# A change to a kernel

A Trainium2 kernel in raw Bass. Each change is traced through the code before it is run; then its result is given, and at the end why.

## The inputs

From the reference program:

~~~python
D_MODEL = 1024
BATCH = 1
SEQ = 512
DEPTH = 2
N_MIXERS = 2
EPS = 1e-6
SSM_EXPAND = 2
SSM_D_INNER = SSM_EXPAND * D_MODEL
SSM_HEAD_DIM = 64
SSM_HEADS = SSM_D_INNER // SSM_HEAD_DIM
SSM_GROUPS = 8
SSM_HEADS_PER_GROUP = SSM_HEADS // SSM_GROUPS
SSM_STATE = 128
SSM_CONV = 4
SSM_CHUNK = 128
SSM_BC_DIM = SSM_GROUPS * SSM_STATE
SSM_CONV_DIM = SSM_D_INNER + 2 * SSM_BC_DIM
SSM_IN_DIM = SSM_D_INNER + SSM_CONV_DIM + SSM_HEADS
ATT_HEAD_DIM = 64
ATT_Q_HEADS = D_MODEL // ATT_HEAD_DIM
ATT_KV_HEADS = 4
ATT_GQA = ATT_Q_HEADS // ATT_KV_HEADS
ATT_WIDTH = ATT_Q_HEADS * ATT_HEAD_DIM
ATT_KV_WIDTH = ATT_KV_HEADS * ATT_HEAD_DIM
ATT_IN_DIM = 2 * ATT_WIDTH + 2 * ATT_KV_WIDTH
WINDOW = 128
ATT_BLOCK = 128
ROPE_THETA = 500000.0
ROPE_DIM = ATT_HEAD_DIM // 4
N_SSM_LAYERS = (DEPTH + 1) // 2
N_ATT_LAYERS = DEPTH // 2
N_META = 16
BLOCK_Q = 128
ROPE_THETA_2 = 10000.0
RMS_EPS = 1e-6
DA_HEADS = 8
DA_HEAD_DIM = 64
DSA_HEADS = 16
DSA_HEAD_DIM = 64
IDX_HEADS = 8
def setup_inputs(seed=0):
    out = dict(first_inputs(seed))
    for name, value in second_inputs(seed + 1).items():
        if name != "x":
            out[name + "_2"] = value
    return out
def setup_inputs(seed=0):
    import zlib
    import numpy as np
    out = dict(_drawn_inputs(seed))
    spreads = {}
    factors = {'att_sinks': 5.256,
     'da_norm_2': 3.997,
     'da_lambda_q1_2': 8.0,
     'da_lambda_k1_2': 3.408,
     'da_lambda_q2_2': 2.951,
     'da_subln_2': 5.237,
     'dsa_norm_2': 6.074,
     'dsa_idx_k_norm_2': 8.0,
     'ffn_norm_2': 4.202,
     'ffn_conv_b_2': 4.296}
    for name, (base, spread) in spreads.items():
        noise = np.random.default_rng([zlib.crc32(name.encode()), seed]).standard_normal(out[name].shape)
        drawn = base * np.exp(spread * noise) if base else spread * noise
        out[name] = __import__('jax').numpy.asarray(drawn.astype(out[name].dtype))
    for name, factor in factors.items():
        out[name] = (out[name] * factor).astype(out[name].dtype)
    return out
~~~

## The kernel

This version passes the check below. Parts that the changes do not touch are left out, as marked.

~~~python
import concourse.bass as bass
from concourse import mybir
from contextlib import ExitStack
import numpy as np
F32 = mybir.dt.float32
F32R = mybir.dt.float32r
BF16 = mybir.dt.bfloat16
I32 = mybir.dt.int32
ACT = mybir.ActivationFunctionType
ALU = mybir.AluOpType
AX = mybir.AxisListType
P = 128
DM = 1024
KT = DM // P
SEQ = 512
# ... lines 16 to 21 left out
GROUPS = 8
CHUNKS = SEQ // P
SSM_HEADS = 32
RPG = SSM_HEADS // GROUPS
KV = 4
# ... lines 27 to 36 left out
def constants():
# ... lines 38 to 41 left out
    for m in range(P):
# ... lines 43 to 45 left out
        elif d < 16:
# ... lines 47 to 52 left out
    before = np.where(np.arange(P)[None] > np.arange(P)[:, None], 0, NEG).astype(np.float32)
# ... lines 54 to 68 left out
    def mark(self, ins):
        ins.then_inc(self.sem, 1)
        self.k += 1
    def settle(self, eng):
        eng.wait_ge(self.sem, self.base + self.k)
    def end(self):
        self.per = self.per or self.k
        assert self.per == self.k
# ... lines 77 to 83 stand in the diff
        if u >= self.units:
            i, u = i + 1, u - self.units
        return None if isinstance(i, int) and i >= self.iterations else (i, u)
class Core:
    def __init__(self, nc, a, out, ctx):
        self.nc, self.a, self.out, self.ctx = nc, a, out, ctx
        sb = self.sb
        self.SLOTS = 6
# ... lines 92 to 123 left out
        names = ("high", "low", "squared", "accumulated", "summed", "rstd_steps", "post_steps", "normalised")
# ... lines 125 to 138 left out
    def part(self, st, u, low):
        at = (2 * (u % st.depth) + low) * st.kt * P
        return self.parts[:, at:at + st.kt * P]
    def load(self, sp, st, i, u, refill=False):
        if refill:
            sp.wait_ge(self.w_low, st.first + st.units * (i - 1) + u + 1)
# ... lines 145 to 148 left out
    def start_stream(self, st):
        st.base = list(self.loads)
        st.first = self.split
        self.split += st.units * st.iterations
        for u in range(st.units):
            self.loads[u] += 16 * st.dmas * st.iterations
    def stream(self, sp, st, nxt):
        if st.iterations > 1:
            with sp.Fori(1, st.iterations) as i:
                for u in range(st.units):
                    self.load(sp, st, i, u, refill=True)
        if nxt is not None:
            sp.wait_ge(self.w_low, st.first + st.units * st.iterations)
            for u in range(nxt.units):
                self.load(sp, nxt, 0, u)
    def high(self, act, st, at):
        if at is None:
            return
        i, u = at
        act.wait_ge(self.loaded[u], st.base[u] + 16 * st.dmas * (i + 1))
        self.nc.scalar.activation(self.part(st, u, 0), self.slot(u, st.kt), ACT.Copy).then_inc(self.w_high, 1)
    def low(self, pool, st, at):
        if at is None:
            return
        i, u = at
        pool.wait_ge(self.w_high, st.first + st.units * i + u + 1)
        self.nc.gpsimd.tensor_tensor(self.part(st, u, 1), self.slot(u, st.kt), self.part(st, u, 0).bitcast(F32), ALU.subtract).then_inc(self.w_low, 1)
    def low_on_vector(self, dve, st, at):
        if at is None:
            return
        i, u = at
        dve.wait_ge(self.w_high, st.first + st.units * i + u + 1)
        self.nc.vector.tensor_tensor(self.part(st, u, 1), self.slot(u, st.kt), self.part(st, u, 0).bitcast(F32), ALU.subtract).then_inc(self.w_low, 1)
    def split_ready(self, pe, st, i, u):
        pe.wait_ge(self.w_low, st.first + st.units * i + u + 1)
    def high_first(self, act, st):
        for u in range(st.depth):
            self.high(act, st, (0, u))
    def low_all(self, pool, st):
        with pool.Fori(0, st.iterations) as i:
            for u in range(st.units):
                self.low(pool, st, (i, u))
    def product(self, st, u, out, x, start=True, stop=True, before=None, tiles=None):
# ... lines 192 to 202 left out
class Spread:
    def __init__(self, k, kt, x, high, low):
        self.k, self.kt, self.x, self.high, self.low = k, kt, x, high, low
        self.base = dict(k.ncount)
        k.ncount["high"] += kt
        k.ncount["low"] += kt
    def act(self, act, f):
        k = self.k
        k.nc.scalar.activation(self.high(f), self.x(f), ACT.Copy).then_inc(k.nsem["high"], 1)
    def dve(self, dve, f):
        k = self.k
        dve.wait_ge(k.nsem["high"], self.base["high"] + f + 1)
        k.nc.vector.tensor_tensor(self.low(f), self.x(f), self.high(f).bitcast(F32), ALU.subtract).then_inc(k.nsem["low"], 1)
    def ready(self, pe, f):
        pe.wait_ge(self.k.nsem["low"], self.base["low"] + f + 1)
    def parts(self, c, n):
        return lambda f: (self.high(f)[:, c:c + n], self.low(f)[:, c:c + n])
# ... lines 220 to 225 left out
def setup(k, first, tables):
    nc, a, ps = k.nc, k.a, k.ps
    with ExitStack() as ctx:
# ... lines 229 to 265 left out
        with nc.Block() as block:
            @block.sync
            def _(sp):
                sp.dma_start(k.cst[:, 0:P], const[:, 0:P]).then_inc(s_ident, 16)
                for j, c in enumerate((0, DM // 2)):
                    sp.dma_start(xin[:, :, c:c + DM // 2], a["x"][0, :, c:c + DM // 2].rearrange("(t p) d -> p t d", p=P)).then_inc(s_x[j], 16)
                sp.dma_start(meta[:], a["meta_tokens_2"]).then_inc(s_x[1], 16)
                for dst, src in rows:
                    sp.dma_start(dst, src).then_inc(s_row, 16)
                sp.dma_start(k.cst[:, P:], const[:, P:]).then_inc(s_cst, 16)
                for u in range(first.units):
                    k.load(sp, first, 0, u)
            @block.gpsimd
            def _(pool):
                pool.dma_start(k.wdt[:], cols(a["ssm_w_in"][0], 0, KT, 6144, SSM_HEADS)).then_inc(s_small, 16)
                for dst, src in small:
                    pool.dma_start(dst, src).then_inc(s_small, 16)
                pool.dma_start(tables.posi, a["positions"].to_broadcast([P, SEQ])).then_inc(s_small, 16)
                pool.wait_ge(s_small, 16 * (2 + len(small)))
                pool.wait_ge(s_cst, 16)
            @block.tensor
            def _(pe):
                pe.wait_ge(s_ident, 16)
                for f in range(KT):
                    pe.wait_ge(s_x[f // 4], 16 * (f // 4 + 1))
                    wait(pe, s_xfree, f - 3)
                    for t in range(4):
                        m = nc.tensor.transpose(ps[:, f % 4, t * P:(t + 1) * P], xin[:, t, f * P:(f + 1) * P], k.ident)
                    m.then_inc(s_xt, 1)
                for f in range(KT):
                    m = nc.tensor.transpose(ps[:, 4, f * META:(f + 1) * META], meta[:, f * P:(f + 1) * P], k.ident[0:META, 0:META])
                m.then_inc(s_xt, 1)
                pe.wait_ge(s_row, 16 * len(rows))
                for t, n in enumerate(V_ROWS):
                    m = nc.tensor.transpose(ps[:, 5 + t // 3, (t % 3) * P:(t % 3) * P + n], stage[0:n, t, :], k.ident[0:n, 0:n])
                m.then_inc(s_vt, 1)
                pe.wait_ge(s_cst, 16)
            @block.scalar
            def _(act):
                for f in range(KT):
                    act.wait_ge(s_xfree, f + 1)
                    act.wait_ge(ns["accumulated"], f + 1)
                    nc.scalar.activation(k.sq[:, 0:SEQ], k.res[:, f, META:T2], ACT.Square).then_inc(ns["squared"], 1)
# ... lines 309 to 383 left out
class Norm:
# ... lines 385 to 424 left out
    def act(self, act):
        nc, n, at = self.k.nc, self.k.nsem, self.base
        nc.scalar.preload_act_table_set("natural_log_exp_and_others")
        if not self.post:
            self.rms(act, 0, self.T, 6, 1)
            self.high(act)
# ... lines 431 to 438 left out
        self.high(act)
    def high(self, act):
        if self.spread:
            for f in range(self.kt):
                act.wait_ge(self.k.nsem["normalised"], self.base["normalised"] + f + 1)
                self.spread.act(act, f)
# ... lines 445 to 463 left out
class StepSizes:
    def __init__(self, k, dts, ctx):
        self.k, self.dts = k, dts
        self.n = CHUNKS * SSM_HEADS
        self.raw, self.e, self.u, self.r, self.big = (
            k.sb("dt_" + x, [P, CHUNKS, SSM_HEADS], F32, ctx) for x in ("raw", "e", "u", "r", "big"))
# ... lines 470 to 481 left out
    def pe_tokens(self, pe):
        nc, k = self.k.nc, self.k
        pe.wait_ge(self.s_rows, 1)
        for c in range(CHUNKS):
            m = nc.tensor.transpose(k.ps[:, 3, c * SSM_HEADS:(c + 1) * SSM_HEADS], self.rows[:, c * P:(c + 1) * P], k.ident[0:SSM_HEADS, 0:SSM_HEADS])
        m.then_inc(self.s_pe, 1)
    def pe_sums(self, pe):
        nc, k, n = self.k.nc, self.k, self.n
        pe.wait_ge(self.steps.sem, 13)
        for c in range(CHUNKS):
# ... lines 492 to 507 left out
        nc.scalar.activation(self.e[:], self.e[:], ACT.Exp, scale=-1.0).then_inc(self.s_act, 1)
        act.wait_ge(self.steps.sem, 4)
        nc.scalar.activation(self.big[:], self.u[:], ACT.Ln).then_inc(self.s_act, 1)
    def act_decays(self, act):
        nc, dts = self.k.nc, self.dts
        act.wait_ge(self.steps.sem, 15)
        nc.scalar.activation(dts[:, 3, :, :], self.e[:], ACT.Exp).then_inc(self.s_act, 1)
        nc.scalar.activation(dts[:, 4, :, :], self.k.ps[:, 4, 0:self.n].rearrange("p (c h) -> p c h", c=CHUNKS), ACT.Exp).then_inc(self.s_act, 1)
    def dve_split(self, dve):
        dve.wait_ge(self.s_split, 1)
        self.k.nc.vector.tensor_tensor(self.w_lo[:], self.k.wdt[:], self.w_hi[:].bitcast(F32), ALU.subtract).then_inc(self.s_split, 1)
    def dve(self, dve):
        k, n, dts, steps = self.k, self.n, self.dts, self.steps
        raw, e, u, r, big = self.raw, self.e, self.u, self.r, self.big
        def do(ins):
            steps.mark(ins)
            steps.settle(dve)
        def head(q):
            return k.drow[:, q:q + 1, :].to_broadcast([P, CHUNKS, SSM_HEADS])
        v = k.nc.vector
        dve.wait_ge(self.s_pe, 2)
        do(v.tensor_tensor(raw[:], k.ps[:, 3, 0:n].rearrange("p (c h) -> p c h", c=CHUNKS), head(1), ALU.add))
        do(v.tensor_scalar(r[:], raw[:], -1.0, None, ALU.mult))
        do(v.tensor_tensor(e[:], raw[:], r[:], ALU.max))
        dve.wait_ge(self.s_act, 1)
        do(v.tensor_scalar(u[:], e[:], 1.0, None, ALU.add))
        dve.wait_ge(self.s_act, 2)
        do(v.tensor_scalar(u[:], u[:], 1.0, None, ALU.subtract))
        do(v.tensor_scalar(r[:], u[:], 1e-30, None, ALU.max))
        do(v.reciprocal(r[:], r[:]))
        do(v.tensor_tensor(r[:], r[:], big[:], ALU.mult))
        do(v.scalar_tensor_tensor(r[:], u[:], 0.0, r[:], ALU.is_le, ALU.add))
        do(v.tensor_tensor(r[:], r[:], e[:], ALU.mult))
        do(v.scalar_tensor_tensor(dts[:, 2, :, :], raw[:], 0.0, r[:], ALU.max, ALU.add))
        do(v.tensor_copy(u[:], dts[:, 2, :, :]))
        do(v.tensor_tensor(dts[:, 0, :, :], u[:], head(3), ALU.mult))
        dve.wait_ge(self.s_pe, 3)
        pre, tot = (k.ps[:, b, 0:n].rearrange("p (c h) -> p c h", c=CHUNKS) for b in (3, 4))
        do(v.tensor_copy(dts[:, 1, :, :], pre))
        do(v.tensor_tensor(e[:], tot, dts[:, 1, :, :], ALU.subtract))
        dve.wait_ge(self.s_act, 4)
def ssm(k, st, nxt, pre, tables):
    nc, ps = k.nc, k.ps
    v = nc.vector
    with ExitStack() as ctx:
        def sb(n, s, d=F32):
            return k.sb("ssm_" + n, s, d, ctx)
        u, cw, cv, zs = k.wide[:, 16:20, 0:3 + SEQ], sb("conv", [P, 4, SEQ]), sb("xbc", [P, 4, SEQ]), k.wide[:, 20:22, 0:SEQ]
        gs = sb("group", [P, 5 * CHUNKS, RPG])
# ... lines 557 to 559 left out
        bc = sb("prefix", [P, CHUNKS, RPG, P])
        scratch = nc.dram_tensor("prefix_rows", (SSM_HEADS, SEQ), F32, kind="Internal").ap()
        s_stored, s_bc = k.sem("ssm_prefix_stored"), [k.sem(f"ssm_prefix_loaded{c}") for c in range(CHUNKS)]
# ... lines 563 to 567 left out
        dts = sb("dts", [P, 5, CHUNKS, SSM_HEADS])
# ... lines 569 to 572 left out
        k.ncount["accumulated"] += 1 + 2 * GROUPS
        k.ncount["squared"] += 2 * GROUPS
        TR, CB, Y, S = ps[:, 2, :], ps[:, 3, :], (ps[:, 5, :], ps[:, 6, :]), ps[:, 7, :]
        def scal(q, c, r=None):
            return gs[:, q * CHUNKS + c, :] if r is None else gs[:, q * CHUNKS + c, r:r + 1]
        with nc.Block() as block:
            @block.sync
            def _(sp):
# ... lines 581 to 589 left out
                def refills(i, s, again=True):
                    for u in range(st.units):
# ... lines 592 to 598 left out
                with sp.Fori(2, GROUPS) as i:
                    refills(i, i - 1)
                for c in range(CHUNKS):
                    prefix(GROUPS - 1, c)
                sp.wait_ge(k.w_low, st.first + st.units * st.iterations)
                for u in range(nxt.units):
                    k.load(sp, nxt, 0, u)
            @block.tensor
            def _(pe):
# ... lines 608 to 624 left out
                def out(s, c):
# ... lines 626 to 637 left out
                    if c < CHUNKS - 1:
                        wait(pe, sem["bt"], n + 1)
                        wait(pe, sem["xd"], n + 1)
                        m = nc.tensor.matmul(S[:, 0:2 * P], bt[:], xd[:], start=True, stop=True)
                    m.then_inc(sem["y"], 1)
                def step(i, lin=True, scan=True):
                    for p in range(6):
                        if lin:
                            piece(i, p)
                        if not scan and p == 0:
                            dt.pe_raw(pe)
                        if not scan and p == 1:
                            dt.pe_tokens(pe)
                        if not scan and p == 3:
                            dt.pe_sums(pe)
                        if scan:
                            if 1 <= p <= 4:
                                out(i - 1, p - 1)
                            if p <= 3:
                                prep(i - 1, p)
                pre.pe(pe)
                step(0, scan=False)
                step(1)
                with pe.Fori(2, GROUPS) as i:
                    step(i)
                step(GROUPS, lin=False)
            @block.scalar
            def _(act):
                def evict(i, p):
                    act.wait_ge(sem["lin_done"], 6 * i + p + 1)
                    k.high(act, st, st.after(i, p, st.depth))
# ... lines 669 to 685 left out
                def step(i, lin=True, scan=True):
                    if scan:
                        wait(act, sem["gate"], 2 * (i - 1))
                        for q in (2, 3, 0, 1):
                            act.wait_ge(sem["conv"], 4 * (i - 1) + q + 1)
                            nc.scalar.activation(cv[:, q, :], cw[:, q, :], ACT.Silu).then_inc(sem["silu"], 1)
                    for p in range(6):
                        if lin:
                            evict(i, p)
                        if not scan and p == 0:
                            dt.act_rows(act)
                        if not scan and p == 1:
                            dt.act_softplus(act)
                        if not scan and p == 3:
                            dt.act_prefix_rows(act)
                            dt.act_decays(act)
                        if scan and p < 4:
                            chunk(i - 1, p)
                k.high_first(act, st)
                dt.act_split(act)
                pre.act(act)
                tables.act(act)
                step(0, scan=False)
                step(1)
                with act.Fori(2, GROUPS - 1) as i:
                    step(i)
                step(GROUPS - 1)
                step(GROUPS, lin=False)
            @block.gpsimd
            def _(pool):
                def scaled_c(s, c):
                    pool.wait_ge(sem["ebc"], 3 * s + c)
                    wait(pool, sem["y"], 4 * s + c)
                    nc.gpsimd.tensor_tensor(cs[:], ebc[:], cv[:, 3:4, c * P:(c + 1) * P].to_broadcast([P, RPG, P]),
                                            ALU.mult).then_inc(sem["cs"], 1)
                def squares(s):
                    for j in range(2):
                        pool.wait_ge(sem["gate"], 2 * s + j + 1)
                        nc.gpsimd.tensor_tensor(sqg[:], yg[:, j, :], yg[:, j, :], ALU.mult).then_inc(n["squared"], 1)
                        pool.wait_ge(n["squared"], 2 * s + b_sq + j + 1)
# ... lines 726 to 740 stand in the diff
                step(0, scan=False)
                step(1)
                with pool.Fori(2, GROUPS - 1) as i:
                    step(i)
                step(GROUPS - 1)
                step(GROUPS, lin=False)
            @block.vector
            def _(dve):
# ... lines 749 to 785 left out
                def carry(s, c):
                    n, b4 = 4 * s + c, [P, RPG, 64]
                    if c == CHUNKS - 1:
# ... lines 789 to 806 left out
                def step(i, lin=True, scan=True):
                    if scan:
                        steps.begin(i - 1)
                        v.tensor_copy(gs[:], dts[:].rearrange("p q c h -> p (q c) h")[:, :, bass.ds(RPG * (i - 1), RPG)]).then_inc(sem["group"], 1)
                        dve.wait_ge(sem["group"], i + 1)
                    if lin:
                        conv_steps.begin(i)
                    for p in range(4):
                        if scan:
# ... lines 816 to 838 stand in the diff
    hs = halves(T)
    per = st.units // ksplit * len(hs)
    tiles = per // len(hs)
    s_done, s_free, s_half = k.project_done, k.project_free, k.project_half
    b_done, b_half = k.projected, k.halved
    k.projected += per * st.iterations
    k.halved += tiles * st.iterations * (ksplit - 1)
    n = k.nsem
# ... lines 847 to 850 left out
    with nc.Block() as block:
        @block.sync
        def _(sp):
            k.stream(sp, st, nxt)
        @block.tensor
        def _(pe):
            def step(i):
                for u in range(st.units):
                    tile, part = divmod(u, ksplit)
                    k.split_ready(pe, st, i, u)
                    for b, (c, w) in enumerate(hs):
                        q = tile * len(hs) + b
                        if part == 0:
                            wait(pe, s_free, per * i + b_done + q - 1)
                        first = isinstance(i, int) and tile == b == 0
                        xs = spread.parts(c, w)
                        m = k.product(st, u, ps[:, q % (2 * ksplit), 0:w], lambda f: xs(part * st.kt + f), start=part == 0, stop=part == ksplit - 1,
                                      before=(lambda f: spread.ready(pe, part * st.kt + f)) if first else None)
                        if part == ksplit - 1:
                            m.then_inc(s_done, 1)
                        elif b == len(hs) - 1:
                            m.then_inc(s_half, 1)
# ... lines 873 to 875 left out
            with pe.Fori(1, st.iterations) as i:
                step(i)
        @block.scalar
        def _(act):
            def step(i):
                for u in range(st.units):
                    tile, part = divmod(u, ksplit)
                    if part == ksplit - 1:
                        act.wait_ge(s_free, per * i + b_done + (tile + 1) * len(hs))
                    else:
                        act.wait_ge(s_half, tiles * i + b_half + tile + 1)
                    k.high(act, st, st.after(i, u, st.depth))
                    if part == ksplit - 1:
                        nc.scalar.activation(k.sq[:, 0:T], stored(tiles * i + tile), ACT.Square).then_inc(n["squared"], 1)
# ... lines 890 to 896 left out
            if st.iterations > 2:
                with act.Fori(1, st.iterations - 1) as i:
# ... lines 899 to 901 left out
        def _(dve):
            for u in range(st.depth):
                k.low_on_vector(dve, st, (0, u))
# ... lines 905 to 911 left out
            def step(i):
                for t in range(tiles):
                    for part in range(ksplit - 1):
                        k.low_on_vector(dve, st, st.after(i, t * ksplit + part, st.depth))
                    for b, (c, w) in enumerate(hs):
                        q = t * len(hs) + b
                        dve.wait_ge(s_done, per * i + b_done + q + 1)
                        store(tiles * i + t, c, w, ps[:, q % (2 * ksplit), 0:w]).then_inc(s_free, 1)
                    k.low_on_vector(dve, st, st.after(i, t * ksplit + ksplit - 1, st.depth))
                    dve.wait_ge(n["squared"], tiles * i + b_sq + t + 1)
                    nc.vector.tensor_tensor(k.acc[:, 0:T], k.acc[:, 0:T], k.sq[:, 0:T], ALU.add).then_inc(n["accumulated"], 1)
                    dve.wait_ge(n["accumulated"], tiles * i + b_acc + t + 2)
            with dve.Fori(0, st.iterations - 1) as i:
                step(i)
            step(st.iterations - 1)
def swa(k, st, nxt, pre):
    nc, ps = k.nc, k.ps
    v = nc.vector
    with ExitStack() as ctx:
# ... lines 931 to 941 left out
        S = ps[:, 2:4, :].rearrange("p b (x j) -> p (b x) j", x=2)
        PT = ps[:, 4:6, :].rearrange("p b (x j) -> p (b x) j", x=2)
        O = (ps[:, 6, :], ps[:, 7, :])
        order = (0, 2, 3)
        HEAD = (0, 2, 1, 3)
        TURNS = (0, 2, 1, 3)
        with nc.Block() as block:
# ... lines 949 to 957 stand in the diff
                    k.split_ready(pe, st, i, q)
                    wait(pe, sem["lin_free"], 6 * i + q - 1)
                    first = isinstance(i, int) and i == q == 0
                    k.product(st, q, ps[:, q % 2, :], k.hx(0, SEQ), before=(lambda f: pre.ready(pe, f)) if first else None).then_inc(sem["lin_done"], 1)
                def rot(s, q):
                    pe.wait_ge(sem["lin_free"], 6 * s + order[q] + 1)
                    if q == 0:
# ... lines 965 to 1007 left out
                def step(i, lin=True, att=True):
                    s = i - 1
                    for q in range(6):
# ... lines 1011 to 1023 left out
                        if lin:
# ... lines 1025 to 1030 left out
                with pe.Fori(2, KV) as i:
                    step(i)
                step(KV, lin=False)
            @block.scalar
            def _(act):
                def evict(i, q):
                    act.wait_ge(sem["lin_done"], 6 * i + q + 1)
                    k.high(act, st, st.after(i, q, st.depth))
# ... lines 1039 to 1042 left out
                    elif q == 1:
# ... lines 1044 to 1065 left out
                def step(i, lin=True, att=True):
                    s = i - 1
                    for q in range(6):
                        if att:
                            if q == 2:
                                vtok(s)
                                exps(s, 0)
                            if q >= 3:
                                store_pt(s, q - 3)
                                exps(s, q - 2)
                        if lin:
                            evict(i, q)
                    if att:
                        store_pt(s, 3)
# ... lines 1080 to 1083 left out
                with act.Fori(2, KV - 1) as i:
                    step(i)
                step(KV - 1)
                step(KV, lin=False)
            @block.vector
            def _(dve):
# ... lines 1090 to 1092 left out
                def step(s):
                    steps.begin(s)
                    do(v.tensor_copy(nsg[:].rearrange("p (b f) -> p f b", b=2),
                                     k.nsink[:, bass.ds(4 * s, 4)].rearrange("p (f b) -> p f b", b=2)))
                    for q in range(3):
                        dve.wait_ge(sem["lin_free"], 6 * s + order[q] + 1)
                        do(v.tensor_tensor(t1[:], raw[:, q, :], k.cos1[:], ALU.mult))
                        dve.wait_ge(sem["rot"], 3 * s + q + 1)
# ... lines 1101 to 1106 stand in the diff
                        do(v.reduce_max(mx[:], S[:, :, k0:2 * P], AX.X))
                        do(v.scalar_tensor_tensor(nm[:], mx[:], -0.125, nsg[:], ALU.mult, ALU.min))
                        v.tensor_tensor(es[:], nm[:], nsg[:], ALU.subtract).then_inc(sem["nm"], 1)
                        dve.wait_ge(sem["es"], 4 * s + n + 1)
                        do(v.tensor_tensor(rd[:], den[:], es[:], ALU.add))
                        do(v.reciprocal(rd[:], rd[:]))
                        wait(dve, sem["t"], 4 * s + n)
# ... lines 1114 to 1128 stand in the diff
    nc, ps = k.nc, k.ps
    v = nc.vector
    NI = 8
    NP = 6 if diff else 4
    whole, halved = range(KT), (range(KT // 2), range(KT // 2, KT))
    if diff:
        slots = [[(q, whole)] for q in range(6)] + [[]]
    else:
        parts = [(j // 2, halved[j % 2]) for j in range(8)]
        slots = [parts[0:2]] + [parts[j:j + 1] for j in range(2, 8)]
    with ExitStack() as ctx:
        def sb(n, s, d=F32):
            return k.sb(f"{name}_{n}", s, d, ctx)
        raw = k.wide[:, 8:10, :] if diff else k.wide[:, 20:22, :]
        rop, t1, t2 = k.wide[:, 10:12, :], k.wide[:, 12:14, :], k.wide[:, 14, :]
        vT, vt = k.wide[:, 15, :], sb("v", [P, 5, P])
        maps = 1 if diff else 2
# ... lines 1146 to 1148 left out
        osq, lnv, rstd = (k.wide[:, j, :] for j in range(19, 22)) if diff else (None,) * 3
        def head(s):
            return k.wide[:, bass.ds(s, 1), :].rearrange("p a t -> p (a t)")
        sem = {x: k.sem(f"{name}_{x}") for x in (
            "lin_done", "lin_free", "cos", "rot", "rope", "v", "s", "nm", "exp", "pn", "t", "pt", "pv", "o") + (
            ("vtr", "osq", "oss", "rstd", "out", "turn") if diff else ())}
# ... lines 1155 to 1157 left out
        O = ps[:, 7, :] if diff else ps[:, 3, P:3 * P]
        def blocks(n):
            return [(b, *TILES[b]) for b in range(n + 1)]
        with nc.Block() as block:
            @block.sync
            def _(sp):
                sync_first(sp)
                k.stream(sp, st, nxt)
# ... lines 1166 to 1172 stand in the diff
                def piece(i, q, tiles):
                    u, b = divmod(q, 2)
                    if tiles[0] == 0:
                        k.split_ready(pe, st, i, u)
                        wait(pe, sem["lin_free"], NP * i + q - 1)
                    first = pre and isinstance(i, int) and i == q == 0
                    m = k.product(st, u, ps[:, b, 0:HALF], k.hx(b * HALF, HALF), before=(lambda f: pre.ready(pe, f)) if first else None, tiles=tiles)
                    if tiles[-1] == KT - 1:
                        m.then_inc(sem["lin_done"], 1)
                def rot(s, q):
# ... lines 1183 to 1185 left out
                    elif not diff:
# ... lines 1187 to 1196 left out
                def scores(s, n):
# ... lines 1198 to 1201 left out
                    elif n < 4 or diff:
# ... lines 1203 to 1205 left out
                    for lo, hi in ((0, min(N, 512)), (512, N)):
                        if lo >= hi:
                            continue
                        masked = not diff or hi > c
                        at = max(lo, c) if diff else lo
# ... lines 1211 to 1213 left out
                        for x in range(2 if masked else 0):
                            mask = k.maskb[0:nq, P:P + nq] if diff else mb[0:nq, n, lo:hi]
                            m = nc.tensor.matmul(S[0:nq, x, at:hi], k.identb[0:nq, 0:nq], mask, start=False, stop=True)
                    m.then_inc(sem["s"], 1)
                def trans(s, n):
                    _, nq = TILES[n]
                    if n == 0:
                        pe.wait_ge(sem["v"], s + 1)
                        if diff:
# ... lines 1223 to 1225 left out
                    if n < 4 or diff:
                        pe.wait_ge(sem["pn"], 5 * s + n + 1)
                    if n == 4 and diff:
                        pe.sem_inc(sem["turn"], 1)
                    if n == 3 and not diff:
# ... lines 1231 to 1235 left out
                def pv(s, n):
# ... lines 1237 to 1239 left out
                    if n == 2 and not diff:
                        pe.wait_ge(sem["exp"], 10 * s + 8)
                    if n == 3 and not diff:
                        pe.wait_ge(sem["pn"], 5 * s + 5)
                    for b, a, w in blocks(n):
                        for x in range(maps):
                            d = slice(0, P) if diff else slice(64 * x, 64 * x + 64)
# ... lines 1247 to 1254 left out
                def step(i, lin=True, att=True, tail=True):
                    s = i - 1
                    for q in range(6):
                        if lin:
                            for j, tiles in slots[q]:
                                piece(i, j, tiles)
                        if q == 0 and diff:
# ... lines 1262 to 1267 left out
                        if q == 0 and not diff:
# ... lines 1269 to 1276 left out
                        if q == 1 and tail and diff:
                            pv(s - 1, 4)
                        if q == 2 and tail and diff:
# ... lines 1280 to 1285 left out
                        for j, tiles in slots[6] if lin and q == 5 else ():
                            piece(i, j, tiles)
                        if att:
                            if q == 5 and not diff:
                                trans(s, 3), scores(s, 4)
                            else:
                                if q >= 1:
                                    scores(s, q - 1)
                                if q == 1 and diff:
# ... lines 1295 to 1301 left out
                with pe.Fori(2, NI) as i:
                    step(i)
                step(NI, lin=False)
                pv(NI - 1, 3), trans(NI - 1, 4), pv(NI - 1, 4)
                if diff:
                    pe.wait_ge(sem["pt"], 5 * NI)
                    pe.wait_ge(sem["o"], 5 * NI)
                    squares(NI - 1)
            @block.scalar
            def _(act):
# ... lines 1312 to 1323 left out
                def vtok(s):
                    if not diff:
# ... lines 1326 to 1353 left out
                def pieces(i, slot):
                    for j, tiles in slots[slot]:
                        if tiles[-1] == KT - 1:
                            evict(i, j)
                            if j % 2:
                                k.high(act, st, st.after(i, j // 2, st.depth))
# ... lines 1360 to 1371 left out
                def step(i, lin=True, att=True, tail=True, norm=True):
                    s = i - 1
                    if not diff:
# ... lines 1375 to 1378 left out
                    for q in range(6):
                        if lin:
                            pieces(i, q)
                        if diff:
# ... lines 1383 to 1395 left out
                        if lin and q == 5:
# ... lines 1397 to 1408 left out
                with act.Fori(3, NI - 1) as i:
                    step(i)
                step(NI - 1)
                step(NI, lin=False)
                store_o(NI - 1, 3), store_pt(NI - 1, 4)
                if diff:
                    rms(NI - 2)
                store_o(NI - 1, 4)
                if diff:
                    squares(NI - 1), take_sum(NI - 1), rms(NI - 1)
            @block.vector
            def _(dve):
# ... lines 1421 to 1428 left out
                def step(s, norm=True):
# ... lines 1430 to 1439 left out
                    for n, (c, nq) in enumerate(TILES):
                        N = c + nq
                        dve.wait_ge(sem["s"], 5 * s + n + 1)
                        if diff:
# ... lines 1444 to 1450 left out
                        wait(dve, sem["t"], 5 * s + n)
                        if diff:
                            do(v.tensor_scalar(rd[0:nq, 1:2], rd[0:nq, 1:2], k.neglam[0:nq, :], None, ALU.mult))
                            do(v.tensor_scalar(pn[0:nq, 0, 0:N], p[0:nq, 1, 0:N], rd[0:nq, 1:2], None, ALU.mult))
                            v.scalar_tensor_tensor(pn[0:nq, 0, 0:N], p[0:nq, 0, 0:N], rd[0:nq, 0:1], pn[0:nq, 0, 0:N],
                                                   ALU.mult, ALU.add).then_inc(sem["pn"], 1)
                        else:
                            do(v.tensor_scalar(pn[0:nq, 0, 0:N], p[0:nq, 0, 0:N], rd[0:nq, 0:1], None, ALU.mult))
# ... lines 1459 to 1471 stand in the diff
    nc, ps, a = k.nc, k.ps, k.a
    v = nc.vector
    NH = 8
    def sb(n, s, d=F32):
        return k.sb("idx_" + n, s, d, ctx)
    rop, raw, t1, t2 = k.wide[:, 0:5, :], k.wide[:, 5:10, :], k.wide[:, 10, :], k.wide[:, 11, :]
    wiT, wi = k.wide[:, 16, :], sb("wi", [P, 5, NH])
# ... lines 1479 to 1487 left out
    def sync_program(sp):
        k.stream(sp, st, vst)
        k.stream(sp, vst, nxt)
    def pool_program(pool):
        for u in range(st.units):
            k.low(pool, st, (0, u))
        k.low_all(pool, vst)
    def pe_program(pe):
# ... lines 1496 to 1505 left out
        for j in range(st.units):
# ... lines 1507 to 1518 left out
        pe.wait_ge(s_free, 2 * st.units)
# ... lines 1520 to 1523 left out
        def values(j):
            k.split_ready(pe, vst, *divmod(j, 4))
            for b in range(2):
                wait(pe, s_vfree, 2 * j + b - 1)
                k.product(vst, j % 4, ps[:, 4 + b, 0:HALF], k.hx(b * HALF, HALF)).then_inc(s_vdone, 1)
# ... lines 1529 to 1555 left out
        values_transposed(7)
        pe.wait_ge(s_rel, 4 * NH)
        pe.wait_ge(s_vout, 8)
    def act_program(act):
        k.high_first(act, st)
        pre.act(act)
        for j, u in enumerate(order):
            for b in range(2):
# ... lines 1564 to 1573 stand in the diff
            if j == 1:
                act.wait_ge(s_ss, 1)
                nc.scalar.activation(both(lnv), ps[:, 4:6, 0:HALF], ACT.Ln, scale=1.0 / P, bias=k.eps[:]).then_inc(s_r, 1)
                act.wait_ge(s_r, 1)
                nc.scalar.activation(rstd, lnv, ACT.Exp, scale=-0.5).then_inc(s_r, 1)
        def store_values(j):
            act.wait_ge(s_vtr, j + 1)
            nc.scalar.activation(vall[:, j, 0:4, :].rearrange("p t d -> p (t d)"), ps[:, 6, :], ACT.Copy)
# ... lines 1582 to 1592 left out
        for n in range(1, 5):
            if n < 4:
                relus(n + 1)
            for j in values_after[n]:
# ... lines 1597 to 1600 left out
                if j + 2 < 8:
                    k.high(act, vst, divmod(j + 2, 4))
# ... lines 1603 to 1647 left out
def ffn_up(k, name, l, st, nxt, pre):
# ... lines 1649 to 1651 left out
    with ExitStack() as ctx:
# ... lines 1653 to 1656 left out
        with nc.Block() as block:
            @block.sync
            def _(sp):
                k.stream(sp, st, nxt)
            @block.tensor
            def _(pe):
                def step(i):
                    for x in range(4):
                        k.split_ready(pe, st, i, x)
                        for b in range(2):
                            wait(pe, s_free, 8 * i + 2 * x + b - 1)
                            first = isinstance(i, int) and x == b == 0
                            k.product(st, x, ps[:, b, 0:HALF], k.hx(b * HALF, HALF), before=(lambda f: pre.ready(pe, f)) if first else None).then_inc(s_done, 1)
                pre.pe(pe)
                step(0)
                with pe.Fori(1, st.iterations) as i:
                    step(i)
            @block.scalar
            def _(act):
                def step(i):
                    for y in range(2):
                        for x in (2 * y, 2 * y + 1):
                            for b in range(2):
                                act.wait_ge(s_done, 8 * i + 2 * x + b + 1)
                                wait(act, s_conv, 4 * i - 3 + x if not isinstance(i, int) or i else 0)
                                nc.scalar.activation(u[:, x, 2 + b * HALF:2 + (b + 1) * HALF], ps[:, b, 0:HALF], ACT.Copy).then_inc(s_free, 1)
                            k.high(act, st, st.after(i, x, st.depth))
                        act.wait_ge(s_conv, 4 * i + 2 * y + 1)
                        nc.scalar.activation(cc[:, 2 * y, :], cc[:, 2 * y, :], ACT.Silu).then_inc(s_silu, 1)
                k.high_first(act, st)
                pre.act(act)
                step(0)
                with act.Fori(1, st.iterations - 1) as i:
                    step(i)
                step(st.iterations - 1)
            @block.vector
            def _(dve):
# ... lines 1694 to 1696 left out
                def step(i):
                    steps.begin(i)
                    for y in range(2):
                        for x in (2 * y, 2 * y + 1):
                            tile = 2 * i + y + FT * (x % 2)
                            dve.wait_ge(s_free, 8 * i + 2 * x + 2)
                            acc = cc[:, x, :]
                            do(v.tensor_scalar(acc, u[:, x, 0:T2], k.col(w0 + tile), k.col(w2 + 2 * FT + tile), ALU.mult, ALU.add))
                            do(v.scalar_tensor_tensor(acc, u[:, x, 1:1 + T2], k.col(w0 + 2 * FT + tile), acc, ALU.mult, ALU.add))
                            v.scalar_tensor_tensor(acc, u[:, x, 2:2 + T2], k.col(w2 + tile), acc, ALU.mult, ALU.add).then_inc(s_conv, 1)
                            dve.wait_ge(s_conv, 4 * i + x + 1)
                            k.low_on_vector(dve, st, st.after(i, x, st.depth))
                        dve.wait_ge(s_silu, 2 * i + y + 1)
                        v.tensor_tensor(k.wide[:, bass.ds(2 * i + y, 1), :].rearrange("p a t -> p (a t)"), cc[:, 2 * y, :], cc[:, 2 * y + 1, :],
                                        ALU.mult).then_inc(s_out, 1)
                        dve.wait_ge(s_out, 2 * i + y + 1)
                    steps.end()
# ... lines 1714 to 1716 left out
                for x in range(st.depth):
                    k.low_on_vector(dve, st, (0, x))
                pre.dve(dve)
                step(0)
                with dve.Fori(1, st.iterations - 1) as i:
# ... lines 1722 to 1730 left out
            def _(pe):
                pre.pe(pe)
                for t in range(4):
                    for g in range(2):
                        for f in range(4):
                            if t == 0:
                                pre.ready(pe, 4 * g + f)
                            m = nc.tensor.transpose(ps[:, 2 * t + g, f * P:(f + 1) * P],
                                                    k.h[:, KT + 4 * g + f, META + t * P:META + (t + 1) * P], k.ident)
                    m.then_inc(s_t, 1)
            @block.scalar
            def _(act):
                pre.act(act)
                for t in range(4):
                    act.wait_ge(s_t, t + 1)
                    nc.scalar.activation(o[:, t, :].rearrange("p (b n) -> p b n", b=2), ps[:, 2 * t:2 * t + 2, :], ACT.Copy).then_inc(s_c, 1)
            @block.vector
            def _(dve):
                pre.dve(dve)
            @block.sync
            def _(sp):
                for t in range(4):
                    sp.wait_ge(s_c, t + 1)
                    sp.dma_start(k.out[0, t * P:(t + 1) * P, :], o[:, t, :]).then_inc(s_out, 16)
                sp.wait_ge(s_out, 64)
def build(nc, a, out, probe=None, dump=None):
    with ExitStack() as ctx:
# ... lines 1758 to 1783 left out
        S = {
            "ssm": Stream(GROUPS, 6, KT, one(w_in, KT, ssm_col)),
            "ssm_out": split(a["ssm_w_out"][0], KT, 2),
            "swa": Stream(KV, 6, KT, swa_unit, dmas=2),
# ... lines 1788 to 1811 left out
                def _(sp):
                    sp.dma_start(dump, k.res[:]).then_inc(s, 16)
                    sp.wait_ge(s, 16)
# ... lines 1815 to 1892 left out
~~~

## The check

Each version is built for the chip and then run in the instruction-level simulator with its race detector on. The run must end, and the outputs must be finite and agree with the reference within bounds. A version can fail by a data race, a semaphore race, a deadlock, NaN or inf, wrong values, a read of memory that it has not written, or a refusal by the build. The simulator fills memory that was never written with NaN and refuses most reads of bytes that still belong to an earlier tile.

## Change 1, to the kernel above

~~~diff
--- before.py
+++ after.py
@@ -77,7 +77,7 @@
 class Stream:
     def __init__(self, iterations, units, kt, source, dmas=1):
         self.iterations, self.units, self.kt, self.source, self.dmas = iterations, units, kt, source, dmas
-        self.depth = 2 if units % 2 == 0 else 3
+        self.depth = 3 if units % 3 == 0 else 2
         assert iterations == 1 or units % self.depth == 0
     def after(self, i, u, d):
         u += d
@@ -726,15 +726,10 @@
                         nc.gpsimd.tensor_tensor(k.acc[:, 0:SEQ], k.acc[:, 0:SEQ], sqg[:], ALU.add).then_inc(n["accumulated"], 1)
                         pool.wait_ge(n["accumulated"], 2 * s + b_acc + j + 2)
                 def step(i, lin=True, scan=True):
-                    for p in range(6):
-                        if lin:
-                            k.low(pool, st, st.after(i, p, st.depth))
-                        if scan and 1 <= p < CHUNKS:
+                    if scan:
+                        for p in range(1, CHUNKS):
                             scaled_c(i - 1, p)
-                    if scan:
                         squares(i - 1)
-                for u in range(st.depth):
-                    k.low(pool, st, (0, u))
                 pool.wait_ge(n["rstd_steps"], k.ncount["rstd_steps"])
                 nc.gpsimd.memset(k.acc[:], 0.0).then_inc(n["accumulated"], 1)
                 pool.wait_ge(n["accumulated"], b_acc + 1)
@@ -816,23 +811,30 @@
                             chunk(i - 1, p)
                         if lin:
                             conv(i, p)
+                            k.low_on_vector(dve, st, st.after(i, p, st.depth))
                         if scan:
                             carry(i - 1, p)
                     if lin:
                         conv_steps.end()
+                        k.low_on_vector(dve, st, st.after(i, 4, st.depth))
                     if scan:
                         gate(i - 1)
                         steps.end()
+                    if lin:
+                        k.low_on_vector(dve, st, st.after(i, 5, st.depth))
                 v.memset(u[:, :, 0:3], 0.0).then_inc(sem["group"], 1)
                 dve.wait_ge(sem["group"], 1)
+                for p in range(st.depth):
+                    k.low_on_vector(dve, st, (0, p))
                 dt.dve_split(dve)
                 pre.dve(dve)
                 tables.dve(dve)
                 dt.dve(dve)
                 step(0, scan=False)
                 step(1)
-                with dve.Fori(2, GROUPS) as i:
+                with dve.Fori(2, GROUPS - 1) as i:
                     step(i)
+                step(GROUPS - 1)
                 step(GROUPS, lin=False)
 def project(k, name, st, nxt, ksplit, x, parts, T, store, stored, pre=None):
     nc, ps = k.nc, k.ps
@@ -949,9 +951,6 @@
             @block.sync
             def _(sp):
                 k.stream(sp, st, nxt)
-            @block.gpsimd
-            def _(pool):
-                k.low_all(pool, st)
             @block.tensor
             def _(pe):
                 def piece(i, q):
@@ -1101,6 +1100,8 @@
                         do(v.tensor_tensor(t2[:], ps[:, 4 + q % 2, :], k.sin1[:], ALU.mult))
                         v.tensor_tensor(rop[:, q, :], t1[:], t2[:], ALU.add).then_inc(sem["rope"], 1)
                         dve.wait_ge(sem["rope"], 3 * s + q + 1)
+                        if q:
+                            k.low_on_vector(dve, st, st.after(s + 1, q - 1, st.depth))
                     for n in range(4):
                         k0 = 0 if n else P
                         dve.wait_ge(sem["s"], 4 * s + n + 1)
@@ -1114,15 +1115,19 @@
                         w = 2 * P - k0
                         v.tensor_tensor(pn[:, :, k0:2 * P], p[:, :, k0:2 * P], rd[:].unsqueeze(2).to_broadcast([P, 4, w]),
                                         ALU.mult).then_inc(sem["pn"], 1)
+                        k.low_on_vector(dve, st, st.after(s + 1, n + 2, st.depth))
                     dve.wait_ge(sem["pv"], 4 * s + 4)
                     dve.wait_ge(sem["lin_free"], 6 * s + 6)
                     for j in range(2):
                         v.tensor_tensor(k.wide[:, bass.ds(2 * s + j, 1), 0:SEQ].rearrange("p a t -> p (a t)"), O[j],
                                         gate[:, bass.ds(2 * s + j, 1), :].rearrange("p a t -> p (a t)"), ALU.mult).then_inc(sem["out"], 1)
                     steps.end()
+                for u in range(st.depth):
+                    k.low_on_vector(dve, st, (0, u))
                 pre.dve(dve)
-                step(0)
-                with dve.Fori(1, KV) as s:
+                for u in range(st.units):
+                    k.low_on_vector(dve, st, st.after(0, u, st.depth))
+                for s in range(KV):
                     step(s)
 def pairs(k, name, st, nxt, diff, pre=None, mb=None, vall=None, head=None):
     sync_first, pool_first, pe_first, act_first, dve_first = head or (lambda engine: None,) * 5
@@ -1166,7 +1171,6 @@
             @block.gpsimd
             def _(pool):
                 pool_first(pool)
-                k.low_all(pool, st)
             @block.tensor
             def _(pe):
                 pe_first(pe)
@@ -1459,13 +1463,21 @@
                             v.tensor_scalar(pn[0:nq, 1, 0:N], p[0:nq, 1, 0:N], rd[0:nq, 1:2], None, ALU.mult).then_inc(sem["pn"], 1)
                         if diff and norm and n == 0:
                             head_norm(s - 2)
+                        for u in {1: [0], 3: [1] if diff else [], 4: [2] if diff else [1]}.get(n, []):
+                            k.low_on_vector(dve, st, st.after(s + 1, u, st.depth))
                     steps.end()
+                for u in range(st.depth):
+                    k.low_on_vector(dve, st, (0, u))
                 if pre:
                     pre.dve(dve)
+                for u in range(st.units):
+                    k.low_on_vector(dve, st, st.after(0, u, st.depth))
                 step(0, norm=False)
                 step(1, norm=False)
-                with dve.Fori(2, NI) as s:
+                with dve.Fori(2, NI - 2) as s:
                     step(s)
+                step(NI - 2)
+                step(NI - 1)
                 if diff:
                     head_norm(NI - 2), head_norm(NI - 1)
 def index(k, st, vst, nxt, pre, mb, vall, ctx):
@@ -1564,10 +1576,10 @@
                 act.wait_ge(s_done, 2 * j + b + 1)
                 dst = wiT if u == 5 else raw[:, u, :]
                 nc.scalar.activation(dst[:, b * HALF:(b + 1) * HALF], ps[:, b, 0:HALF], ACT.Copy).then_inc(s_free, 1)
-            if j + 2 < st.units:
-                k.high(act, st, (0, j + 2))
-            else:
-                k.high(act, vst, (0, j + 2 - st.units))
+            if j + st.depth < st.units:
+                k.high(act, st, (0, j + st.depth))
+            elif j >= st.units - vst.depth:
+                k.high(act, vst, (0, j + vst.depth - st.units))
             if j == 0:
                 act.wait_ge(s_free, 2)
                 nc.scalar.activation(kn, raw[:, 4, :], ACT.Square).then_inc(s_sq, 1)
~~~

### Trace

1. Hunks in order.
 - `Stream.depth` becomes 3 when `units % 3 == 0`, else 2. It governs the `parts` slots and every `st.after(..., st.depth)`.
 - ssm pool: all `k.low` calls leave; `scaled_c` and `squares` stay.
 - ssm vector: lows of units 0..depth-1 before `dt.dve_split`, then one low per `p` inside `step`. The loop is cut to `Fori(2, GROUPS - 1)` plus `step(GROUPS - 1)`.
 - swa: the pool block goes; lows move to vector at the start, after `pre.dve`, at `q` 1 and 2, and at each `n`. The loop is unrolled.
 - pairs: `low_all` leaves pool; lows move to vector, and the last two steps are unrolled.
 - index: the `k.high` refill guard uses `st.depth` and `vst.depth`.

2. Depth and storage. `"ssm": Stream(GROUPS, 6, KT, ...)` and `"swa": Stream(KV, 6, ...)` go from 2 to 3. `part` needs `2 * 3 * 8 * 128` = 6144 elements per partition. The `parts` allocation is left out. The differential `pairs` has pieces 0..5 under `divmod(q, 2)`, so 3 units, and already had depth 3 under the old rule. If its `kt` is 8, that size was already in use. Slot reuse: `evict(i, p)` waits `lin_done` at `6 * i + p + 1`, then writes unit p+3 into slot p % 3, whose reader was unit p. TensorE completes matmuls in program order, so that wait covers the slot.

3. Operands. `low_on_vector` is a `tensor_tensor` over `slot`, `part(...,0)` and `part(...,1)`. The kernel text already uses it in `project` and `ffn_up`, and its three operands are 128-partition SBUF tensors. Both inputs start in one quadrant as far as the slices show, since these take `[:, ...]`, so the VectorE hang rule about different quadrants is not met.

4. The ssm start on each engine. Who supplies lows 0, 1, 2? Vector does, through `for p in range(st.depth): k.low_on_vector(dve, st, (0, p))`. Each waits `w_high` at `st.first + p + 1`, and ScalarE opens with `k.high_first(act, st)`, which gives three highs. `w_low` therefore reaches `st.first + 3`.

5. Next on vector come `dt.dve_split(dve)`, `pre.dve(dve)`, `tables.dve(dve)` and `dt.dve(dve)`, all before `step(0, scan=False)`. Low (0,3) stands in `step(0)` at p = 0, after `conv(0, 0)`. Can vector finish `dt.dve` without low (0,3)? Its waits are `s_pe` 2, `s_act` 1, `s_act` 2, `s_pe` 3 and `s_act` 4.

6. `s_pe` 2. TensorE in `step(0, scan=False)` runs p = 0: `piece(0, 0)`, `dt.pe_raw`; p = 1: `piece(0, 1)`, `dt.pe_tokens`, which ends `m.then_inc(self.s_pe, 1)`. Only units 0 and 1 are needed. ScalarE runs `evict(0, 0)`, `dt.act_rows`, `evict(0, 1)`, `dt.act_softplus`. Its highs there are units 3 and 4, which need the initial loads only; all six slots are loaded in `setup` through `first.units`. This part closes, and `s_act` reaches 2 with the `Exp` and the `Ln`.

7. Count of marks in `dt.dve`: raw, r, e, u make 4. Then u, r, reciprocal, r, r, r, `dts[2]`, u and `dts[0]` make 13. This matches `pe.wait_ge(self.steps.sem, 13)` in `pe_sums`. So vector supplies the thirteenth mark and then stands at `dve.wait_ge(self.s_pe, 3)`.

8. Where does the third `s_pe` come from? It is `pe_sums`, called at `if not scan and p == 3: dt.pe_sums(pe)`. In the same pass of the loop `if lin: piece(i, p)` stands first, so `piece(0, 2)` and `piece(0, 3)` precede it on TensorE. The body of `piece` in ssm is left out. The stream has six units for six pieces, and ScalarE puts unit p+depth in after piece p, so piece p reads unit p. It must have the split of unit 3, that is `w_low >= st.first + 4`.

9. `w_low` stands at `st.first + 3`. Is there another writer for the fourth? The removed pool lines were the independent supplier: `for u in range(st.depth)` and `k.low(pool, st, st.after(i, p, st.depth))`. Pool now has `scaled_c` and `squares` only. The sole supplier left is `k.low_on_vector(dve, st, st.after(0, 0, 3))` in vector's `step(0)`, behind `dt.dve`. The cycle:
 - vector waits `s_pe` 3;
 - TensorE must pass `piece(0, 3)` first and waits for low (0,3);
 - low (0,3) is queued behind vector's wait.

 A wait on vector's queue holds all that follows it; the Trainium skill's page on the overview gives each engine its own stream and counter, joined only by semaphores.

10. Cross-check through ScalarE, in printed lines. `dt.dve` ends with `dve.wait_ge(self.s_act, 4)`. The third and fourth increments are in `act_decays`, at p = 3 after `evict(0, 3)`, whose first line is `act.wait_ge(sem["lin_done"], 6 * i + p + 1)` = 4. Four finished pieces need the low of unit 3 again. The circle holds even if the third `s_pe` could come earlier. At depth 3 the prelude covers units 0, 1 and 2, one short of what p = 3 needs.

11. The remaining places, briefly.
 - ssm steady state: `low(after(i, 4))` stands before `gate` and `low(after(i, 5))` after it, while the highs stand at the head of `evict`. The sync-queue interleaving of prefixes and loads is left out, so that part stays open.
 - swa: lows 0..2, then units 3, 4, 5 of iteration 0 and 0, 1, 2 of iteration 1 before `step(0)`. In `step(s)` come `q - 1` = 0, 1 and `n + 2` = 2..5, six per step, with `None` past the end. The counts agree.
 - pairs: `u` takes 0, 1, 2 for diff and 0, 1 otherwise. With `st.after(s + 1, u, depth)` this reaches iteration s + 2, None for s = 6 and 7, which is why those two steps are unrolled.
 - index: j = 0..2 gives highs 3..5, j = 3 none, j = 4 and 5 give `vst` 0 and 1. They land in slots 0 and 1, whose last readers, units 3 and 4, are done by then.

12. Weighing. The cycle in steps 8 to 10 lies in the first program block after setup and depends on no schedule. No earlier race or illegal operand appears in the printed lines. An unseen support is that `piece(0, 3)` waits for its split; without that wait it would race on `parts`. The forecast is that the run stops in ssm with vector at `s_pe` 3, TensorE at `w_low`, and ScalarE at `lin_done`.

Verdict before the run: it deadlocks (chance of passing: 3 in 100).

### Result

The version deadlocked.

~~~text
DeadlockException: Deadlock detected!
simulate(): machine quiescent with 7 timeline(s) still parked — deadlock:
  Core 0: PE waits for PL, PL waits for ACT, ACT waits for PE.
  The program has branches, so an instruction said to be still to come may never run.
  Core 0: PE is stuck at I-556 (EventSemaphore, just before kernel.py:199): weights_low (Sem108) is 3 and must be >= 4. PL I-10115 (TensorTensor, kernel.py:175) would add 1, but comes 83 instructions after I-1612, where PL is stuck; 151 more instructions would add to it.
  Core 0: PL is stuck at I-1612 (EventSemaphore, just before kernel.py:719): ssm_ebc (Sem151) is 0 and must be >= 1. ACT I-1338 (Activation, kernel.py:685) would add 1, but comes 30 instructions after I-1294, where ACT is stuck; 11 more instructions would add to it.
  Core 0: ACT is stuck at I-1294 (EventSemaphore, just before kernel.py:169): ssm_lin_done (Sem138) is 3 and must be >= 4. PE I-580 (Matmult, kernel.py:199) would add 1, but comes 24 instructions after I-556, where PE is stuck; 14 more instructions would add to it.
  Core 0: DVE is stuck at I-1830 (TensorCopy, kernel.py:546): dt_products (Sem159) is 2 and must be >= 3. PE I-587 (Matmult, kernel.py:495) would add 1, but comes 30 instructions after I-556, where PE is stuck.
  Core 0: SP is stuck at I-275 (DMACopy, kernel.py:596): dt_rows_stored (Sem162) is 1 and must be >= 2. ACT I-1298 (Activation, kernel.py:504) would add 1, but comes 3 instructions after I-1294, where ACT is stuck.
~~~

## Trying a fix

Steps 8 to 10 found it: `weights_low` 3 below 4, `dt_products` 2 below 3, `ssm_lin_done` 3 below 4. Low (0,3) must precede `dt.dve`. `dt_rows_stored` 1 below 2 likely hides a second circle, because ScalarE's refill-dependent high (1,0) now precedes `dt.act_prefix_rows`; it is deferred.

~~~diff
--- before.py
+++ after.py
@@ -666,5 +666,6 @@
                 def evict(i, p):
                     act.wait_ge(sem["lin_done"], 6 * i + p + 1)
-                    k.high(act, st, st.after(i, p, st.depth))
+                    if p != 3 or not isinstance(i, int) or i:
+                        k.high(act, st, st.after(i, p, st.depth))
                     if p < 4:
                         wait(act, sem["conv"], 4 * i - 3 + p if not isinstance(i, int) or i else 0)
@@ -700,4 +701,5 @@
                             dt.act_prefix_rows(act)
                             dt.act_decays(act)
+                            k.high(act, st, st.after(i, p, st.depth))
                         if scan and p < 4:
                             chunk(i - 1, p)
@@ -812,5 +814,6 @@
                         if lin:
                             conv(i, p)
-                            k.low_on_vector(dve, st, st.after(i, p, st.depth))
+                            if scan or p:
+                                k.low_on_vector(dve, st, st.after(i, p, st.depth))
                         if scan:
                             carry(i - 1, p)
@@ -830,4 +833,5 @@
                 pre.dve(dve)
                 tables.dve(dve)
+                k.low_on_vector(dve, st, st.after(0, 0, st.depth))
                 dt.dve(dve)
                 step(0, scan=False)
~~~

`evict(0, 0)` supplies the high for low (0,3) once `pre.dve` and `tables.dve` are done, so `piece(0, 3)`, `pe_sums` and `act_decays` can follow. `if scan or p` keeps one low per unit, and the order of highs stays. Deferring high (1,0) works with either order on the sync queue. The remaining risk lies in later iterations, where left-out waits around gate, carry and prefix could close another circle. Chance of passing: 77 in 100.

The patched version passed the check.

The run confirms that the patched version ends with agreeing values; it was not run on a chip. The patch cures the circle. "Low (0,3) must precede `dt.dve`" is too strict: it need only precede the `s_pe` 3 wait. The second circle was a guess at the left-out sync order; no run tested that hunk alone. Vector now waits for high (0,3) before `dt.dve`, and high (1,0) now stands behind the prefix rows and the decays on ScalarE's queue.

## Why change 1 failed

The message blames a Pool `TensorTensor` for the missing increment. That is likely a much later low; by the code the next one due is vector's, so the circle is PE and DVE. In the passing kernel Pool made these lows on its own queue, outside vector's waits.

The deciding rule is that a queue does not pass its own waits; the Trainium skill's account gives the engines separate instruction streams joined by semaphores. A chip would hang too.

The trace in hindsight. The forecast was right, and by the right cause. Steps 8 and 9 decided it, with step 10 as a second path.

Step 9's "Pool now has `scaled_c` and `squares` only" misses that Pool also keeps `nc.gpsimd.memset(k.acc[:], 0.0)` and its waits. None of them makes a low, so the circle stands.

Recounted and right: 13 marks in `dt.dve` before the `s_pe` 3 wait, 6 lows per swa step.

Step 8 rested on the left-out body of `piece`; the message settles that it waits for its split. Step 2's storage for `parts` was unseen and raised no refusal. Step 11 rested on six units in the index stream and left the ssm sync order open. The failing run stops too early to settle these; the patched version passes, so neither stopped it, though the left-out lines stay unseen.

To carry over. When work moves from an independent queue onto an engine that also waits for others, list for each wait on that engine what its supplier needs of the moved work first, directly or through other engines, and check that this stands ahead of the wait; here the prelude gave 3 splits and p = 3 needed 4.
